# A change to a kernel

A Trainium2 kernel in raw Bass. Each change is traced through the code before it is run; then its result is given, and at the end why.

## The inputs

From the reference program:

~~~python
D_MODEL = 1024
BATCH = 1
SEQ = 256
DEPTH = 2
N_HEADS = 16
HEAD_DIM = D_MODEL // N_HEADS
ATTN_W = N_HEADS * HEAD_DIM
DIL_PAIRS = ((128, 1), (512, 4), (2048, 16))
N_DIL = len(DIL_PAIRS)
BLOCK = 128
KV_RANK = 256
N_IDX_HEADS = 8
IDX_DIM = 64
TOPK_MAX = 256
N_MEM = 256
N_CROSS_HEADS = 4
CROSS_HEAD_DIM = 64
CROSS_WIDTH = N_CROSS_HEADS * CROSS_HEAD_DIM
REL_BUCKETS = 32
REL_MAX_DIST = 2048
D_FF_DENSE = 2816
N_EXPERTS = 8
TOP_K_EXPERTS = 2
D_FF_EXPERT = 3584
RMS_EPS = 1e-6
NEG_INF = -1e30
A_IN = N_DIL * ATTN_W + 2 * ATTN_W + CROSS_WIDTH
B_IN = ATTN_W + KV_RANK + N_IDX_HEADS * IDX_DIM + IDX_DIM + N_IDX_HEADS + CROSS_WIDTH
OUT_IN = ATTN_W + CROSS_WIDTH
N_EVEN = (DEPTH + 1) // 2
N_ODD = DEPTH // 2
kernel_name = "hybrid_dilated_dsa_moe_decoder"
_drawn_inputs = setup_inputs
def setup_inputs(seed: int = 0) -> dict:
    key = jax.random.key(seed)
    ks = iter(jax.random.split(key, 32))
    nrm = lambda shape, fan_in: jax.random.normal(next(ks), shape, jnp.float32) * (fan_in ** -0.5)
    gain = lambda shape: 1.0 + 0.02 * jax.random.normal(next(ks), shape, jnp.float32)
    D = D_MODEL
    return {
        "x": jax.random.normal(next(ks), (BATCH, SEQ, D), jnp.float32),
        "mem": jax.random.normal(next(ks), (BATCH, N_MEM, D), jnp.float32),
        "rel_bias": 0.2 * jax.random.normal(next(ks), (REL_BUCKETS, N_HEADS), jnp.float32),
        "mem_norm": gain((D,)),
        "final_norm": gain((D,)),
        "mixer_norm": gain((DEPTH, D)),
        "ffn_norm": gain((DEPTH, D)),
        "w_mem_kv": nrm((DEPTH, D, 2 * CROSS_WIDTH), D),
        "w_out": nrm((DEPTH, OUT_IN, D), OUT_IN),
        "even_w_in": nrm((N_EVEN, D, A_IN), D),
        "even_w_gate": nrm((N_EVEN, D, D_FF_DENSE), D),
        "even_w_up": nrm((N_EVEN, D, D_FF_DENSE), D),
        "even_w_down": nrm((N_EVEN, D_FF_DENSE, D), D_FF_DENSE),
        "odd_w_in": nrm((N_ODD, D, B_IN), D),
        "odd_kv_norm": gain((N_ODD, KV_RANK)),
        "odd_w_uk": nrm((N_ODD, KV_RANK, N_HEADS, HEAD_DIM), KV_RANK),
        "odd_w_uv": nrm((N_ODD, KV_RANK, N_HEADS, HEAD_DIM), KV_RANK),
        "odd_w_router": nrm((N_ODD, D, N_EXPERTS), D),
        "odd_w_gate": nrm((N_ODD, N_EXPERTS, D, D_FF_EXPERT), D),
        "odd_w_up": nrm((N_ODD, N_EXPERTS, D, D_FF_EXPERT), D),
        "odd_w_down": nrm((N_ODD, N_EXPERTS, D_FF_EXPERT, D), D_FF_EXPERT),
    }
def setup_inputs(seed=0):
    import zlib
    import numpy as np
    out = dict(_drawn_inputs(seed))
    spreads = {}
    factors = {'mem_norm': 4.842, 'final_norm': 2.879, 'odd_kv_norm': 3.261}
    for name, (base, spread) in spreads.items():
        noise = np.random.default_rng([zlib.crc32(name.encode()), seed]).standard_normal(out[name].shape)
        drawn = base * np.exp(spread * noise) if base else spread * noise
        out[name] = __import__('jax').numpy.asarray(drawn.astype(out[name].dtype))
    for name, factor in factors.items():
        out[name] = (out[name] * factor).astype(out[name].dtype)
    return out
~~~

## The kernel

This version passes the check below. Parts that the changes do not touch are left out, as marked.

~~~python
import math
from contextlib import ExitStack
import numpy as np
import concourse.bass as bass
from concourse import mybir
F32 = mybir.dt.float32
F32R = mybir.dt.float32r
I32 = mybir.dt.int32
U32 = mybir.dt.uint32
ALU = mybir.AluOpType
ACT = mybir.ActivationFunctionType
P = 128
D = 1024
DC = D // P
SEQ = 256
TT = SEQ // P
HEADS, HD = 16, 64
PAIRS = HEADS // 2
# ... lines 19 to 28 left out
RC = RANK // P
# ... lines 30 to 34 left out
FE = 3584
WIDE = 1024
NT = -(-FE // WIDE)
FTS = [min(WIDE, FE - WIDE * j) for j in range(NT)]
# ... lines 39 to 47 left out
NARROW = DC * EXPERTS
COPIES = 32
# ... lines 50 to 77 left out
def stage_units(kind, j):
    return FTS[j] // P if kind == "down" else DC * FTS[j] // UNIT
# ... lines 80 to 109 left out
        last, loaded = [None] * SLOTS, [0] * SLOTS
# ... lines 111 to 144 left out
class Pair:
    def __init__(self, l, idx, par, span=None):
        self.l, self.idx, self.par = l, idx, par
        self.span = [idx] if span is None else list(span)
# ... lines 149 to 169 left out
    last = PAIRS // 2 - 3
# ... lines 171 to 179 left out
def build(nc, x, mem, rel_bias, gains, final_norm, consts, w_mem_kv, w_out, even_w_in, even_w_gate,
          even_w_up, even_w_down, odd_w_in, odd_w_uk, odd_w_uv, odd_w_router, odd_w_gate, odd_w_up,
          odd_w_down, out):
    scratch = nc.dram_tensor("bias_rows", [COPIES, HEADS, 384], F32, kind="Internal").ap()
# ... lines 184 to 205 left out
    with ExitStack() as ctx:
# ... lines 207 to 210 left out
        ps = ctx.enter_context(nc.psum_tensor("ps", [P, 8, 512], F32))
# ... lines 212 to 214 left out
        bias = big[:, 9216:13312].rearrange("p (h s) -> p h s", h=HEADS)
# ... lines 216 to 218 left out
        X = sb("X", [P, TT, D])
        XH = sb("XH", [P, TT, D])
        h_two = sb("h_two", [P, DC, 2, SEQ], F32R)
# ... lines 222 to 226 left out
        relb = sb("relb", [BUCKETS, HEADS])
# ... lines 228 to 251 left out
        ebuf = qT[0:HEADS, :, :, :].rearrange("h r b n -> h (r b n)")[:, 0:384]
# ... lines 253 to 275 left out
        g_hi = m_hi[:, 0:4, :].rearrange("p c n -> p (c n)").rearrange("p (c n) -> p c n", c=DC)
        g_lo = m_lo[:, 0:4, :].rearrange("p c n -> p (c n)").rearrange("p (c n) -> p c n", c=DC)
# ... lines 278 to 299 left out
        s_con, s_rel, s_idn, s_gns, s_one = map(sem, ("consts_in", "rel_in", "ident_in", "gains_in", "one_ready"))
        s_x, s_mem = ([sem(f"{n}{t}_in") for t in range(TT)] for n in ("x", "mem"))
        s_e, s_eb, s_scrw, s_bias, s_bm = map(sem, ("rel_rows", "rel_rows_sb", "rows_out", "bias_in", "bias_masked"))
        s_ss, s_ms, s_sd, s_rstd, s_xh, s_ntr, s_nhi, s_nlo = map(
            sem, ("sum_squares", "mean_square", "root", "rstd", "normalised", "norm_turned", "norm_hi", "norm_lo"))
# ... lines 305 to 335 left out
        NORM_MEM, NORM_MIX0, NORM_FFN0, NORM_MIX1, NORM_FFN1, NORM_END = range(6)
# ... lines 337 to 339 left out
        XH_AT = {NORM_MEM: 0, NORM_MIX0: QT, NORM_MIX1: 2 * QT}
        XR = {NORM_MIX0: 0, NORM_FFN0: QT, NORM_MIX1: 2 * QT, NORM_FFN1: 3 * QT}
# ... lines 342 to 348 left out
        def score_columns(pair, hh, t, b0, b1):
            if pair.nbr == 1:
                n0 = SEQ if pair.cross else P
                src = ps[:, hh, (0, n0)[t]:(n0, n0 + SEQ)[t]]
            elif t == 0:
                src = ps[:, hh, b0 * P:b1 * P]
            elif b1 <= 2:
                src = ps[:, (2, 7)[hh], b0 * SEQ:b1 * SEQ]
            else:
                src = ps[:, pair.bank(pair.nbr), hh * SEQ:(hh + 1) * SEQ]
            return src.rearrange("p (b s) -> p b s", b=b1 - b0)
# ... lines 360 to 394 left out
        def _(sp):
            def load(i, first, units, src, n=UNIT):
                prev = [U.previous[u] for u in units]
                if prev[0] is not None:
                    sp.wait_ge(s_lo, along(i, first, [p + 1 for p in prev]))
                slot = U.slot[units[0]]
                dst = raw[slot][:, 0:n].rearrange("p (c n) -> p c n", c=src.shape[1])
                sp.dma_start(dst, src).then_inc(s_raw[slot], 16)
# ... lines 403 to 430 left out
            sp.dma_start(ident, consts[:, C_ID:C_ID + P]).then_inc(s_idn, 16)
# ... lines 432 to 438 left out
            def ffn_load(i, first, ns):
                kind, c0 = FFN[ns[0]]
                c = along(i, first, [FFN[n][1] for n in ns])
                src = ffn_w[kind][:, bass.ds(c, 1), :] if kind == "down" else ffn_w[kind][:, :, bass.ds(c * P, P)]
                load(i, first, [U.at[("ffn", n)] for n in ns], src)
# ... lines 444 to 453 left out
            for half in range(2):
                dst = raw[U.slot[u]].rearrange("p (c n) -> p c n", c=DC)[:, :, half * HD:(half + 1) * HD]
                sp.dma_start(dst, w_in[1][:, :, O_KI:O_KI + HD]).then_inc(s_raw[U.slot[u]], 16)
# ... lines 457 to 462 left out
            def half_load(i, e):
                kind, j, q = ORDER[2 * i]
                if kind == "down":
                    src = expert_w[kind][:, bass.ds(e * (FE // P) + j * WIDE // P + q, 2), :]
                else:
                    n = HALF // FTS[j]
                    src = expert_w[kind][:, bass.ds(e * DC + q * n // 2, n), j * WIDE:j * WIDE + FTS[j]]
                s = ring_slot(i)
                dst = ring[s].rearrange("p (c n) -> p c n", c=src.shape[1])
                sp.dma_start(dst, src).then_inc(s_ring[s], 16)
# ... lines 473 to 505 left out
        def _(pool):
# ... lines 507 to 509 left out
            pool.wait_ge(s_eb, 1)
            pool.wait_ge(s_x[TT - 1], 16)
            src = ebuf.rearrange("h (o j) -> h o j", o=1).broadcast_to([HEADS, COPIES, 384])
            pool.dma_start(scratch.rearrange("p h j -> h p j"), src).then_inc(s_scrw, 16)
            pool.dma_start(con[:, C_MASK:C_HOT], consts[:, C_MASK:C_HOT]).then_inc(s_con, 16)
            pool.wait_ge(s_scrw, 16)
            for p0 in range(0, P, COPIES):
                skew = bass.AP(scratch.tensor, P - 1 - p0, [[HEADS * 384 - 1, COPIES], [384, HEADS], [1, 256]])
# ... lines 518 to 522 left out
                    pool.wait_ge(s_at[0]["probs"], 2 * g - 2)
                for b in range(NBR):
                    m = con[:, C_MASK + b * 256:C_MASK + (b + 1) * 256].rearrange("p (o s) -> p o s", o=1)
                    nc.gpsimd.tensor_tensor(bmp[:, par, :, b, :], bias[:, bass.ds(2 * g, 2), :],
                                            m.broadcast_to([P, 2, 256]), ALU.add).then_inc(s_bm, 1)
            mask_pair(0, 0, True)
            mask_pair(1, 1, True)
            with pool.Fori(1, PAIRS // 2) as i:
                for par in range(2):
                    mask_pair(2 * i + par, par, False)
            for g in range(2):
                for m in range(3):
                    u = U.at[("pair", 1, g, m)]
                    slot, n = U.slot[u], width(pair_at(1, g), m)
                    pool.wait_ge(s_hi, u + 1)
                    nc.gpsimd.tensor_tensor(w_lo[:, slot, 0:n], raw[slot][:, 0:n], w_hi[:, slot, 0:n].bitcast(F32),
                                            ALU.subtract).then_inc(s_plo, 1)
            def save(rows, tile, count):
                pool.dma_start(rows[0:SEQ, :].rearrange("(t p) d -> p t d", p=P), tile[:, :, :]).then_inc(s_saved, 16)
                pool.dma_start(rows[SEQ:SEQ + CAP, :], tile[:, 0, :]).then_inc(s_saved, 16)
            pool.wait_ge(s_xr, QT * 3)
            save(sum_rows, X, 0)
            pool.wait_ge(s_xrow, TT)
            save(token_rows, XH, 2)
            pool.wait_ge(s_saved, 4 * 16)
            pool.sem_inc(s_added, 1)
            pool.wait_ge(s_tab, 1)
            n_pass = pool.value_load(itab[0:1, 0:1], min_val=EXPERTS, max_val=NPASS)
            with pool.Fori(0, n_pass) as p:
                pool.wait_ge(s_y, p + 1)
                pool.wait_ge(s_now, p + 1)
                pool.sem_inc(s_turn, 1)
                pool.indirect_dma_start(sum_rows, bass.IndirectOffsetOnAxis(ap=row_now[:, 0:1], axis=0), ysb, None,
                                        compute_op=ALU.add).then_inc(s_put, 16)
                pool.wait_ge(s_put, 16 * p + 16)
                pool.sem_inc(s_added, 1)
                pool.wait_ge(s_idx, p + 2)
                pool.sem_inc(s_turn, 1)
                pool.indirect_dma_start(picked, None, token_rows,
                                        bass.IndirectOffsetOnAxis(ap=row_next[:, 0:1], axis=0)).then_inc(s_rows, 16)
            pool.wait_ge(s_fgin, 16)
            pool.wait_ge(s_xadd, 3)
            pool.wait_ge(s_qss, 3)
            nc.gpsimd.tensor_tensor(X[:, 1, 0:512], X[:, 1, 0:512], fin_gain[:, 0:512], ALU.mult).then_inc(s_fg, 1)
        @block.tensor
        def _(pe):
            mm, tr = nc.tensor.matmul, nc.tensor.transpose
            def mm3(dst, a, b, start, stop, **kw):
                mm(dst, a[0], b[0], start=start, stop=False, **kw)
                mm(dst, a[0], b[1], start=False, stop=False, **kw)
                return mm(dst, a[1], b[0], start=False, stop=stop, **kw)
            def split(i, first, units, c, n=UNIT):
                pe.wait_ge(s_lo, along(i, first, [u + 1 for u in units]))
                slot = U.slot[units[0]]
                return tuple(w[:, slot, 0:n].rearrange("p (c n) -> p c n", c=c) for w in (w_hi, w_lo))
            def part(pr_, *ix):
                return tuple(a[ix] for a in pr_)
            A_ = slice(None)
            HS, MS, CS = (h_hi, h_lo), (m_hi, m_lo), (c_hi, c_lo)
            def tok(t):
                return slice(t * P, (t + 1) * P)
            def keep_warm(n, bank):
# ... lines 585 to 592 stand in the diff
                        if k in PLAIN:
                            pe.wait_ge(s_xr, XR[k] - 1 + c // (DC // 2))
                        else:
                            pe.wait_ge(s_xh, XH_AT[k] + TT + TT * (c // (DC // 2)))
                    for t in range(TT):
                        last = tr(norm_bank(c)[:, tok(t)], (X if k in PLAIN else XH)[:, t, c * P:(c + 1) * P], ident)
                    last.then_inc(s_ntr, 1)
            def product(dst, w, src, kc, norm=None):
# ... lines 601 to 607 stand in the diff
                n = pair.before() + m
                if not (isinstance(n, int) and n < 2):
                    pe.wait_ge(S["evacuated"], n - 1)
                if pair.l == 0 and m == 0 and norm is None:
                    pe.wait_ge(S["third_read"], PAIRS if pair.cross else pair.g)
                src, kc = (CS, RC) if pair.kind == "odd" and m > 0 else (HS, DC)
                if src is CS:
                    pe.wait_ge(s_clo, RC)
                w = split(pair.idx, pair.span[0], pair.unit(m), kc, width(pair, m))
                product(ps[:, pair.bank(m), 0:SEQ], w, src, kc, norm)
            def turn_values(pair):
                S = s_at[pair.l]
                pe.wait_ge(S["evacuated"], pair.before() + pair.mats)
                for t in range(TT):
                    last = tr(value_bank(pair)[:, tok(t)], vT[:, tok(t)], ident)
                last.then_inc(S["turned_v"], 1)
            def keys(pair):
                return kx[:, pair.l * XPAIRS + pair.gs[0] - PAIRS, :] if pair.cross else kT[:, pair.par, :]
            def scores(pair):
                S = s_at[pair.l]
                pe.wait_ge(S["evacuated"], pair.before() + (1 if pair.cross else pair.nbr + 1))
                pe.wait_ge(S["scores_read"], 2 * pair.g + 1)
                k = keys(pair)
                if pair.nbr == 1:
                    turns = [[(0, 0), (1, 0)]] * 2
                else:
                    turns = [[(1, 2), (0, 0), (0, 1), (0, 2), (1, 0), (1, 1)], [(1, 0), (0, 0), (0, 1), (0, 2), (1, 1), (1, 2)]]
                for i in range(len(turns[0])):
                    for hh in range(2):
                        t, b = turns[hh][i]
                        r = slice(HD * hh, HD * hh + HD)
                        if (hh, b) == (1, 2) and t:
                            pe.wait_ge(S["third_left"], pair.g + 1)
                        last = mm(score_columns(pair, hh, t, b, b + 1)[:, 0, :], qT[r, pair.par, b, tok(t)],
                                  k[r, 0:SEQ if pair.cross or t else P], start=True, stop=True)
                        if (hh, b) == (0, 2) and t:
                            last.then_inc(S["third_left"], 1)
                        if i == len(turns[0]) - 1:
                            last.then_inc(S["scores"], 1)
            def turn_probs(pair, hh):
                S = s_at[pair.l]
                pe.wait_ge(S["probs"], 2 * pair.g + hh + 1)
                pe.wait_ge(S["probsT"], 2 * pair.g + 1 + (hh if one_bank(pair) else 0))
                if pair.kind == "even" and not hh:
                    pe.wait_ge(S["values"], pair.g + 1)
                for a, b in ([(0, 0), (1, 2), (2, 1), (3, 3)] if pair.cross else [(0, 0), (1, 1), (2, 2)]):
                    last = tr(turned(pair, hh)[:, tok(b)], probs(pair, hh)[:, tok(a)], ident)
                last.then_inc(S["probs_turned"], 1)
            def mix(pair):
                S = s_at[pair.l]
                pe.wait_ge(S["probsT"], 2 * pair.g + 3)
                pe.wait_ge(S["mix_lo"], pair.g + 1)
                if not pair.cross:
                    pe.wait_ge(S["values"], pair.g + 1)
                v = (vx[:, pair.l * XPAIRS + pair.gs[0] - PAIRS, :, :] if pair.cross else vN[:, :, :])
                for t in range(TT):
                    for hh in range(2):
                        h = slice(HD * hh, HD * hh + HD)
                        n0 = 0 if pair.cross else P * t
                        last = mm(ps[h, 6, n0:SEQ], v[:, t, h], probs_turned(pair, hh)[:, SEQ * t:SEQ * (t + 1) - n0],
                                  start=(t == 0), stop=(t == TT - 1))
                        if t == TT - 1:
                            last.then_inc(S["mixed"], 1)
            def out_unit(l, ch):
                if ch == 0:
                    pe.wait_ge(s_at[l]["evacuated"], pair_at(l, NPAIR - 1).before() + 1)
                    pe.wait_ge(s_at[l]["scores_read"], 2 * PAIRS + 1)
                    if l == 0:
                        pe.wait_ge(s_at[l]["third_read"], PAIRS)
                    else:
                        pe.wait_ge(s_at[l]["values"], PAIRS)
                pe.wait_ge(s_at[l]["mix_lo"], ch + 2)
                w = split(0, 0, [U.at[("out", l, ch)]], 1)
                for t in range(TT):
                    for hf in range(2):
                        last = mm3(out_banks(t)[:, hf, :], part(MS, A_, ch, tok(t)),
                                   part(w, A_, 0, slice(hf * 512, (hf + 1) * 512)), ch == 0, ch == NPAIR - 1,
                                   skip_group_check=True)
                        if ch == NPAIR - 1 and (t, hf) != (1, 1):
                            last.then_inc(s_row0, 1)
                last.then_inc(s_used, 1)
            def step(now, nxt, aft):
                l = now.l
                def p(*ms):
                    for m in ms:
                        if m < nxt.mats:
                            project(nxt, m)
                if isinstance(now.g, int) and now.g >= LATE:
                    ahead = {LATE: ((), (0,)), LATE + 1: ((1, 2), (3,)), LATE + 2: ((4, 5), (6,))}[now.g]
                    if not now.cross:
                        project(nxt, 0)
                        turn_values(now)
                        project(aft, 0)
                    for hh in range(2):
                        for ch in ahead[hh]:
                            out_unit(l, ch)
                        turn_probs(now, hh)
                    if nxt is not None:
                        scores(nxt)
                    mix(now)
                    return
                p(0)
                if not now.cross:
                    turn_values(now)
                p(1)
                turn_probs(now, 0)
                p(2, 3)
                turn_probs(now, 1)
                scores(nxt)
                p(4)
                mix(now)
            def stream(l, norm=None, behind_queries=None):
                pe.sem_inc(s_at[l]["mixed"], 1)
                pe.sem_inc(s_at[l]["probs_turned"], 1)
                first = pair_at(l, 0)
                for m in range(first.mats):
                    project(first, m, norm if m == 0 else None)
                    if m == 0 and behind_queries is not None:
                        behind_queries()
                if l == 0:
                    pe.wait_ge(s_me, 2 * 2)
                scores(first)
                steps(l, pe, step)
# ... lines 731 to 742 stand in the diff
                if n == 4:
                    pe.wait_ge(s_eb, 1)
                for k in range(2):
                    c = 2 * q + k
                    if l == 0:
                        pe.wait_ge(s_nlo, DC * NORM_MEM + c + 1)
                    for j in range(XPAIRS):
                        mm3(mem_bank(l, 0)[:, j * SEQ:(j + 1) * SEQ], part(w, A_, k, tok(j)), part(MS, A_, c, A_),
                            c == 0 and j == 0, c == DC - 1, skip_group_check=True)
                    for t in range(TT):
# ... lines 753 to 761 stand in the diff
            def ffn_unit(i, first, ns, start=False, stop=False, norm=None):
                kind, c0 = FFN[ns[0]]
                c = along(i, first, [FFN[n][1] for n in ns])
                w = split(i, first, [U.at[("ffn", n)] for n in ns], 1 if kind == "down" else DC)
                par = c0 % 2
                if kind == "down":
                    pe.wait_ge(s_fa, c + 1)
                    for t in range(TT):
                        for hf in range(2):
                            last = mm3(ps[:, 2 * t + hf, :], part((f_hi, f_lo), A_, par, tok(t)),
                                       part(w, A_, 0, slice(hf * 512, (hf + 1) * 512)), start, stop, skip_group_check=True)
                            if stop and (t, hf) != (1, 1):
                                last.then_inc(s_row0, 1)
                    last.then_inc(s_used, 1)
                    return
                if c0 >= 2:
                    pe.wait_ge(s_gs if kind == "gate" else s_us, c - 1)
                bank = (4 if kind == "gate" else 6) + par
                for k in range(DC):
                    if norm is not None:
                        pe.wait_ge(s_nlo, DC * norm + k + 1)
                    mm(ps[:, bank, :], w[0][:, k, :], h_two[:, k, :, :].rearrange("p s n -> p (s n)"),
# ... lines 784 to 789 stand in the diff
            pe.wait_ge(s_diag, 1)
            mm(ps[:, 0, 0:SEQ], ones, diag, start=True, stop=True).then_inc(s_rb, 1)
            for n in range(2, 8):
                ffn_unit(0, 0, [n], start=FFN[n] == ("down", 0))
            span = range(1, FFN_LOOPS)
            with pe.Fori(1, FFN_LOOPS) as i:
                for k in range(6):
                    ffn_unit(i, 1, [2 + 6 * b + k for b in span])
            for n in range(2 + 6 * FFN_LOOPS, len(FFN)):
                ffn_unit(0, 0, [n], stop=FFN[n] == ("down", FC - 1))
            keep_warm(12, 4)
            norm_turn(NORM_MIX1)
            w = split(0, 0, [U.at[("idx", IDX_KEY)]], DC)
            product(ps[:, 2, 0:SEQ], w, HS, DC, NORM_MIX1)
            def narrow(u, sb_count):
                product(ps[0:8, 7, 0:SEQ], split(0, 0, [u], DC, NARROW), HS, DC, NORM_FFN1 if sb_count == 2 else None)
                yield
                pe.wait_ge(s_nar, sb_count)
                for t in range(TT):
                    last = tr(ps[:, 7, 256 + t * 8:256 + (t + 1) * 8], nar[:, tok(t)], ident[0:8, 0:8])
                yield last
            for j in range(4):
                w = split(0, 0, [U.at[("idx", IDX_Q + j)]], DC)
                product(ps[:, 3 + j // 2, (j % 2) * SEQ:(j % 2 + 1) * SEQ], w, HS, DC)
            turning = narrow(U.at[("idx", IDX_W)], 1)
            next(turning)
            def latent(n):
                w = split(0, 0, [U.at[("idx", IDX_C + n)]], 4)
                for t in range(TT):
                    for c in range(4):
                        last = mm3(ps[:, 5 + t, 0:RANK], part(HS, A_, 4 * n + c, tok(t)), part(w, A_, c, A_),
                                   n == 0 and c == 0, n == 1 and c == 3, skip_group_check=True)
                last.then_inc(s_used, 1)
            for h in range(IDX_HEADS):
                if h == 2:
                    next(turning).then_inc(s_wi, 1)
                pe.wait_ge(s_qie, 1 + h // 4)
                if h >= 2:
                    pe.wait_ge(s_rl, h - 1)
                r = slice(HD * (h % 2), HD * (h % 2) + HD)
                mm(ps[:, h % 2, 0:P], qiT[r, h // 2, 0:P], kiT[r, 0:P], start=True, stop=True)
                mm(ps[:, h % 2, P:CAUSAL], qiT[r, h // 2, P:SEQ], kiT[r, :], start=True, stop=True).then_inc(s_isc, 1)
            latent(0)
            latent(1)
            def turn_latent():
                keep_warm(8, 4)
                pe.wait_ge(s_cch, 4)
                for c in range(RC):
                    for t in range(TT):
                        last = tr(ps[:, 2, c * SEQ + t * P:c * SEQ + (t + 1) * P], cN[:, t, c * P:(c + 1) * P], ident)
                last.then_inc(s_ctr, 1)
                keep_warm(8, 4)
            pe.wait_ge(s_rl, IDX_HEADS)
            pe.wait_ge(s_wie, 1)
            stream(1, behind_queries=turn_latent)
            norm_turn(NORM_FFN1)
            turning = narrow(U.at[("router", 0)], 2)
            next(turning)
            next(turning).then_inc(s_lg, 1)
            keep_warm(8, 2)
            pe.wait_ge(s_sl, 1)
            mm(ps[:, 6, 0:8], tri, sel[:, 0, :], start=True, stop=True)
# ... lines 852 to 855 left out
            def gather_first():
# ... lines 857 to 859 left out
                for c in range(DC):
# ... lines 861 to 865 left out
            def gather(p):
                pe.wait_ge(s_rows, 16 * p)
                for c in range(DC):
# ... lines 869 to 888 left out
            def expert_unit(u, p):
# ... lines 890 to 893 left out
                if kind == "down":
# ... lines 895 to 898 left out
                    for hf in range(2):
                        last = mm3(ps[:, 4 + hf, :], (e_hi[:, j % 2, q, :], e_lo[:, j % 2, q, :]),
                                   tuple(a[:, slot, hf * 512:(hf + 1) * 512] for a in (w_hi, w_lo)),
                                   j == 0 and q == 0, j == NT - 1 and q == last_q)
                else:
# ... lines 904 to 906 left out
                    for k in range(2):
                        w = tuple(a[:, slot, k * 512:(k + 1) * 512] for a in (w_hi, w_lo))
                        if FTS[j] == WIDE:
                            last = mm3(ps[:, b0 + k, :], part((g_hi, g_lo), A_, q, A_), w, q == 0, q == last_q)
                        else:
                            last = mm3(ps[:, b0, :], part((g_hi, g_lo), A_, 2 * q + k, A_), w,
# ... lines 913 to 917 left out
                for k in range(FTS[j] // P):
                    last = tr(hidden_banks(j)[:, tok(k)], eh[:, tok(k)], ident)
                last.then_inc(s_ht, 1)
            pe.wait_ge(s_cnt, 1)
            gather_first()
            pe.wait_ge(s_tab, 1)
            n_pass = pe.value_load(itab[0:1, 0:1], min_val=EXPERTS, max_val=NPASS)
            index(0)
            with pe.Fori(0, n_pass) as p:
                for u in range(PASS_UNITS):
                    if u in (0, DC // 2):
                        pe.wait_ge(s_glo, 2 * p + 1 + 2 * u // DC)
                    if u == TURN_AT[0]:
                        pe.wait_ge(s_idx, p + 1)
                    if u in TURN_AT:
                        if u == TURN_AT[2]:
                            pe.wait_ge(s_idx, p + 2)
                        turn_hidden(TURN_AT.index(u), p)
                    if u == INDEX_AT:
                        pe.wait_ge(s_elo, NT * p + 1 + 2)
                        index(p + 1)
                    if u == NEXT_AT:
                        gather(p + 1)
                    expert_unit(u, p)
            combine_last()
        @block.scalar
        def _(act):
            A = nc.scalar.activation
            def hi(i, first, units, n=UNIT):
                slot = U.slot[units[0]]
                act.wait_ge(s_raw[slot], along(i, first, [16 * U.loads[u] for u in units]))
                prev = [U.previous[u] for u in units]
                if prev[0] is not None:
                    act.wait_ge(s_used, along(i, first, [p + 1 for p in prev]))
                nc.scalar.copy(w_hi[:, slot, 0:n], raw[slot][:, 0:n]).then_inc(s_hi, 1)
            def hi_mat(pair, m):
                if pair is not None and not pair.cross and m < pair.mats:
                    hi(pair.idx, pair.span[0], pair.unit(m), width(pair, m))
            def norm_stats(k):
                src = XH if k == NORM_MEM else X
                if k == NORM_MEM:
                    act.wait_ge(s_one, 1)
                    A(small[:, 56:57], small[:, 57:58], ACT.Sqrt)
                elif k == NORM_MIX0:
                    act.wait_ge(s_rstd, 1)
                if k > NORM_MIX0:
                    act.wait_ge(s_con, 16)
                    A(small[:, 56:57], con[:, C_ONES:C_ONES + 1], ACT.Sqrt)
                if k == NORM_END:
                    act.wait_ge(s_xadd, TT)
                for t in range(TT):
                    if t == 1 and k in PLAIN:
                        norm_hi(k)
                    if k <= NORM_MIX0:
                        act.wait_ge((s_mem, s_x)[k][t], 16)
                        A((z, pr)[t][:, 0:D], src[:, t, :], ACT.Square, accum_out=ss[:, t:t + 1]).then_inc(s_ss, 1)
                    else:
                        for hf in range(2):
                            act.wait_ge(s_xr, XR[k] - QT + 2 * t + hf + 1)
                            if k == NORM_FFN1 and (t, hf) == (1, 1):
                                narrow_out(U.at[("router", 0)], 2)
                            q = slice(hf * 512, (hf + 1) * 512)
# ... lines 980 to 992 stand in the diff
                    return
                act.wait_ge(s_used, along(pair.idx, pair.span[0], [u + 1 for u in pair.unit(m)]))
                if pair.gs[0] == NPAIR - 1:
                    act.wait_ge(S["scores"], 2 * (pair.g - 2) + 2)
                elif not (isinstance(pair.g, int) and pair.g < 2):
                    act.wait_ge(S["mixed"], 2 * pair.g - 1)
                if not pair.cross and m == pair.nbr + 1 and not (isinstance(pair.g, int) and pair.g < 1):
                    act.wait_ge(S["turned_v"], pair.g)
                dst = qT[:, pair.par, m, :] if m < pair.nbr else kT[:, pair.par, :] if m == pair.nbr else vT[:, :]
                nc.scalar.copy(dst, ps[:, pair.bank(m), 0:SEQ]).then_inc(S["evacuated"], 1)
            def exps(pair, hh):
                S = s_at[pair.l]
                act.wait_ge(S["max"], 2 * pair.g + hh + 1)
                if pair.kind == "even" and hh:
                    act.wait_ge(S["summed"], 2 * pair.g + 1)
                zv, pv, n0 = views(pair, hh)
                for t, (a, b) in enumerate(((0, n0), (n0, n0 + SEQ))):
                    last = A(pv[:, :, a:b], zv[:, :, a:b], ACT.Exp, bias=nmx[:, hh, t:t + 1], accum_out=den[:, hh, t:t + 1])
                last.then_inc(S["exp"], 1)
            def probsT(pair, hh):
                S = s_at[pair.l]
                act.wait_ge(S["probs_turned"], 2 * pair.g + hh + 2)
                act.wait_ge(S["mixed"], 2 * pair.g + 1)
                n = 512 if pair.cross else CAUSAL
                nc.scalar.copy(probs_turned(pair, hh)[:, 0:n], turned(pair, hh)[:, 0:n]).then_inc(S["probsT"], 1)
            def step(now, nxt, aft):
                S = s_at[now.l]
                def e(m):
                    if now.gs[-1] < LATE:
                        evac(nxt, m)
                    elif not now.cross and m < XPAIRS:
                        evac((nxt, aft)[m], 0)
                def values():
                    if not now.cross:
                        act.wait_ge(S["turned_v"], now.g + 1)
                        nc.scalar.copy(vN[:, :, :].rearrange("p t n -> p (t n)"), value_bank(now)).then_inc(S["values"], 1)
                if now.l == 1:
                    hi_mat(aft, 0)
                exps(now, 0)
                if now.kind == "even":
                    def h(m):
                        hi_mat(aft, m)
                        outs(hi, now, m)
                    e(0)
                    values()
                    h(0)
                    e(1)
                    exps(now, 1)
                    h(1)
                    probsT(now, 0)
                    e(2)
                    h(2)
                    e(3)
                    probsT(now, 1)
                    h(3)
                    e(4)
                    h(4)
                else:
                    exps(now, 1)
                    e(0)
                    values()
                    outs(hi, now, 0)
                    probsT(now, 0)
                    e(1)
                    e(2)
                    probsT(now, 1)
                    outs(hi, now, 1)
                    hi_mat(aft, 1)
                    hi_mat(aft, 2)
                    outs(hi, now, 2)
                act.wait_ge(S["mixed"], 2 * now.g + 3)
                nc.scalar.copy(m_hi[:, bass.ds(now.g, 1), :].rearrange("p o n -> p (o n)"), ps[:, 6, 0:SEQ]).then_inc(S["mix_hi"], 1)
                outs(hi, now, 5)
            def stream(l, done):
                act.sem_inc(s_at[l]["probsT"], 1)
                a, b = pair_at(l, 0), pair_at(l, 1)
                for m in range(done, a.mats):
                    hi_mat(a, m)
                for m in range(a.mats):
                    evac(a, m)
# ... lines 1073 to 1083 stand in the diff
                nc.scalar.copy(kx[:, two, :].rearrange("p j n -> p (j n)"), mem_bank(l, 0)).then_inc(s_me, 1)
                nc.scalar.copy(vx[:, two, :, :], mem_bank(l, 1).rearrange("p (t j n) -> p j t n", t=TT, j=XPAIRS)).then_inc(s_me, 1)
            for n in range(1, 4):
                hi(0, 0, [U.at[("mem", n)]])
            norm_stats(NORM_MIX0)
            for n in range(4, SLOTS):
                hi(0, 0, [U.at[("mem", n)]])
            mem_out(0)
            norm_hi(NORM_MIX0)
            for n in range(SLOTS, 8):
                hi(0, 0, [U.at[("mem", n)]])
            for m in range(3):
                hi_mat(pair_at(0, 0), m)
            mem_out(1)
            act.wait_ge(s_scrw, 16)
            stream(0, 3)
            norm_stats(NORM_FFN0)
            A(small[:, 56:57], con[:, C_ONES:C_ONES + 1], ACT.Silu)
            for n in range(4, SLOTS):
                hi(0, 0, [U.at[("ffn", n)]])
            def half_copy(i, first, ns):
                kind, c0 = FFN[ns[0]]
                if kind == "down":
                    return
                k = int(kind == "up")
                act.wait_ge(s_used, along(i, first, [U.at[("ffn", n)] + 1 for n in ns]))
                if c0:
                    act.wait_ge((s_gs, s_us)[k], along(i, first, [FFN[n][1] for n in ns]))
                nc.scalar.copy(fcp[k], ps[:, (4, 6)[k] + c0 % 2, SEQ:2 * SEQ]).then_inc((s_gc, s_uc)[k], 1)
            def silu(i, first, ns):
                if FFN[ns[0]][0] != "gate":
                    return
                c0 = FFN[ns[0]][1]
                c = along(i, first, [FFN[n][1] for n in ns])
                act.wait_ge(s_gr, c + 1)
                if c0 >= 2:
                    act.wait_ge(s_fh, along(i, first, [2 * FFN[n][1] - 2 for n in ns]))
                A(fsg[:, c0 % 2, :], fgr[:, c0 % 2, :], ACT.Silu).then_inc(s_fs, 1)
            def after_unit(n):
                return U.at[("ffn", n)] + SLOTS
            for n in range(8):
                half_copy(0, 0, [n])
                hi(0, 0, [after_unit(n)])
                silu(0, 0, [n])
            span = range(1, FFN_LOOPS - 1)
            with act.Fori(1, FFN_LOOPS - 1) as i:
                for k in range(6):
                    ns = [2 + 6 * b + k for b in span]
                    half_copy(i, 1, ns)
                    hi(i, 1, [after_unit(n) for n in ns])
                    silu(i, 1, ns)
            for n in range(2 + 6 * (FFN_LOOPS - 1), len(FFN)):
                half_copy(0, 0, [n])
                if n < len(FFN) - 1:
                    hi(0, 0, [after_unit(n)])
                silu(0, 0, [n])
            norm_stats(NORM_MIX1)
            hi(0, 0, [U.at[("idx", IDX_W)]], NARROW)
            norm_hi(NORM_MIX1)
            def narrow_out(u, count):
                act.wait_ge(s_used, u + 1)
                nc.scalar.copy(nar, ps[0:8, 7, 0:SEQ]).then_inc(s_nar, 1)
            act.wait_ge(s_used, U.at[("idx", IDX_KEY)] + 1)
            nc.scalar.copy(kiT[:, :], ps[:, 2, 0:SEQ])
            for j in range(2):
                act.wait_ge(s_used, U.at[("idx", IDX_Q + 2 * j + 1)] + 1)
                nc.scalar.copy(qiT[:, 2 * j:2 * j + 2, :].rearrange("p a n -> p (a n)"), ps[:, 3 + j, :]).then_inc(s_qie, 1)
# ... lines 1151 to 1181 left out
            def expert_hi(u, p):
# ... lines 1183 to 1186 left out
                nc.scalar.copy(w_hi[:, slot, :], ring[s][:, (u % 2) * UNIT:(u % 2 + 1) * UNIT]).then_inc(s_hi, 1)
# ... lines 1188 to 1197 left out
            def gathered(p):
                for c in range(DC):
# ... lines 1200 to 1205 left out
            def hidden_hi(j, p):
                act.wait_ge(s_ht, NT * p + j + 1)
                n = FTS[j]
                nc.scalar.copy(e_hi[:, j % 2, :, :].rearrange("p k n -> p (k n)")[:, 0:n],
# ... lines 1210 to 1258 left out
        def _(dve):
            V = nc.vector
            def rest(dst, src, lead):
                return V.tensor_tensor(dst, src, lead.bitcast(F32), ALU.subtract)
# ... lines 1263 to 1269 left out
            def lo_mat(pair, m):
                if pair is not None and not pair.cross and m < pair.mats:
                    lo(pair.idx, pair.span[0], pair.unit(m), width(pair, m))
            def rest_scaled(dst, src, gain, lead):
                return V.scalar_tensor_tensor(out=dst, in0=src, scalar=gain, in1=lead.bitcast(F32),
# ... lines 1275 to 1279 left out
            def norm_rows(k):
                src = XH if k == NORM_MEM else X
                if k <= NORM_MIX0:
                    dve.wait_ge(s_ss, TT * (k + 1))
                    V.tensor_scalar(ms, ss, 1.0 / D, EPS, ALU.mult, ALU.add).then_inc(s_ms, 1)
                else:
                    n = TT * (NORM_MIX0 + 1) + QT * (k - NORM_FFN0)
                    dve.wait_ge(s_ss, n + 3)
                    V.tensor_scalar(fma, qss[:, :, 0], 1.0 / D, EPS, ALU.mult, ALU.add).then_inc(s_nma, 1)
                    dve.wait_ge(s_nma, k - NORM_MIX0)
# ... lines 1290 to 1295 left out
                if k == NORM_MIX0:
                    dve.wait_ge(s_ntr, DC)
                for hf in range(2):
                    q = slice(hf * 512, (hf + 1) * 512)
                    for t in range(TT):
                        V.tensor_scalar(XH[:, t, q], src[:, t, q], rstd[:, t:t + 1], None, ALU.mult).then_inc(s_xh, 1)
            def norm_lo(k):
                hi_, lo_ = (m_hi, m_lo) if k == NORM_MEM else (h_hi, h_lo)
                for c in range(DC):
                    dve.wait_ge(s_nhi, DC * k + c + 1)
                    rest_scaled(lo_[:, c, :], norm_bank(c), gn[:, GCOL[k] + c:GCOL[k] + c + 1],
                                hi_[:, c, :]).then_inc(s_nlo, 1)
            def read_scores(pair, hh, t, b0, b1):
                zv, pv, n0 = views(pair, hh)
                dst = zv[:, b0:b1, (0, n0)[t]:(n0, n0 + SEQ)[t]]
                src = score_columns(pair, hh, t, b0, b1)
                if pair.cross:
                    return V.tensor_scalar(dst, src, SCALE, None, ALU.mult)
                cols = slice(P, SEQ) if t == 0 else slice(0, SEQ)
                add = bmp[:, pair.par, hh, b0:b1, cols] if pair.l == 0 else bias[:, bass.ds(2 * pair.g + hh, 1), cols]
                return V.scalar_tensor_tensor(out=dst, in0=src, scalar=SCALE, in1=add, op0=ALU.mult, op1=ALU.add)
# ... lines 1317 to 1336 left out
            def head_probs(pair, hh):
# ... lines 1338 to 1342 left out
                src = pv[:, 0, :]
                if pair.nbr == NBR:
# ... lines 1345 to 1350 left out
                    src = tmp[:, :]
# ... lines 1352 to 1354 left out
                for t, (a, b) in enumerate(((0, n0), (n0, n0 + SEQ))):
                    last = V.tensor_scalar(probs(pair, hh)[:, a:b], src[:, a:b], rden[:, hh, t:t + 1], None, ALU.mult)
                last.then_inc(S["probs"], 1)
            def step(now, nxt, aft):
# ... lines 1359 to 1370 left out
                else:
                    head_probs(now, 1)
                    outs(lo_now, now, 0)
                    if now.cross and nxt is not None:
# ... lines 1375 to 1380 left out
                if nxt is not None and not now.cross:
                    head_scores(nxt)
                if nxt is not None and now.l == 1:
# ... lines 1384 to 1415 left out
            norm_rows(NORM_MEM)
            lo(0, 0, [U.at[("mem", 0)]])
            norm_lo(NORM_MEM)
            for n in range(1, 4):
                lo(0, 0, [U.at[("mem", n)]])
            norm_rows(NORM_MIX0)
            for n in range(4, SLOTS):
                lo(0, 0, [U.at[("mem", n)]])
            norm_lo(NORM_MIX0)
# ... lines 1425 to 1627 left out
            def summed(a, add, b, into):
                junk = tmp[:, junks[0]:junks[0] + 8]
                junks[0] += 8
                return V.scalar_tensor_tensor(out=junk, in0=a, scalar=1.0 if add is None else add, in1=b,
                                              op0=ALU.mult if add is None else ALU.add, op1=ALU.mult, accum_out=into)
# ... lines 1633 to 1648 left out
            def gathered(p):
                for c in range(DC):
# ... lines 1651 to 1759 left out
~~~

## The check

Each version is built for the chip and then run in the instruction-level simulator with its race detector on. The run must end, and the outputs must be finite and agree with the reference within bounds. A version can fail by a data race, a semaphore race, a deadlock, NaN or inf, wrong values, a read of memory that it has not written, or a refusal by the build. The simulator fills memory that was never written with NaN and refuses most reads of bytes that still belong to an earlier tile. The race detector takes semaphore waits and drains, with what follows from them, as order. Queue order serves between TensorE's matmuls and transposes, except in the row-tile case below; on another engine it does not order a compute instruction's write after an earlier compute instruction's read, whatever the distance. It also counts as data races, when nothing orders them, two engines on one PSUM bank and 32-partition quadrant, reads included; two matmuls from different row tiles of one tiling mode into one bank and quadrant; and two Pool instructions in which different Q7 cores both read or both write the same 16 partitions, the cores being counted from each operand's start partition. A wait on an engine's compute instruction covers its earlier compute instructions. Most reads of SBUF or PSUM bytes last written under another tensor's name are refused, padding included.

## Change 1, to the kernel above

~~~diff
--- before.py
+++ after.py
@@ -585,8 +585,8 @@
                 two = h_two[:, 0, :, :].rearrange("p s n -> p (s n)")
                 for _ in range(n):
                     mm(ps[:, bank, :], h_hi[:, 0, 0:P], two, start=True, stop=True)
-            def norm_turn(k):
-                for c in range(DC):
+            def norm_turn(k, chunks=range(4)):
+                for c in chunks:
                     if DC * k + c >= 4:
                         pe.wait_ge(s_nlo, DC * k + c - 3)
                     if c % (DC // 2) == 0:
@@ -601,7 +601,9 @@
                 for c in range(kc):
                     if norm is not None:
                         pe.wait_ge(s_nlo, DC * norm + c + 1)
-                    last = mm3(dst, part(w, A_, c, A_), part(src, A_, c, A_), c == 0, c == kc - 1)
+                    last = mm3(dst, part(w, A_, c, A_), part(src, A_, c, A_), c == 0, c == kc - 1, skip_group_check=True)
+                    if norm not in (None, NORM_MIX0) and c + 4 < DC:
+                        norm_turn(norm, [c + 4])
                 last.then_inc(s_used, 1)
             def project(pair, m, norm=None):
                 S = s_at[pair.l]
@@ -731,12 +733,12 @@
                 for ch in range(LATE, NPAIR):
                     out_unit(l, ch)
             pe.wait_ge(s_one, 2)
-            for _ in range(8):
+            for _ in range(10):
                 mm(ps[:, 3, 0:SEQ], zq[:, 0:P], zq[:, 0:SEQ], start=True, stop=True)
+            pe.wait_ge(s_idn, 16)
+            norm_turn(NORM_MEM)
             pe.wait_ge(s_rel, 32)
             mm(ps[0:HEADS, 2, 0:384], relb[:, :], con[0:BUCKETS, C_HOT:C_HOT + 384], start=True, stop=True).then_inc(s_e, 1)
-            pe.wait_ge(s_idn, 16)
-            norm_turn(NORM_MEM)
             for n in range(8):
                 l, q = n // 4, n % 4
                 w = split(0, 0, [U.at[("mem", n)]], 2)
@@ -753,9 +755,11 @@
                         last = mm3(mem_bank(l, 1)[:, t * SEQ:(t + 1) * SEQ], part(MS, A_, c, tok(t)),
                                    part(w, A_, k, slice(XPAIRS * P, 2 * XPAIRS * P)),
                                    c == 0 and t == 0, c == DC - 1, skip_group_check=True)
+                    if n == 0:
+                        norm_turn(NORM_MEM, [2 * c + 4, 2 * c + 5])
                 last.then_inc(s_used, 1)
-                if n == 3:
-                    norm_turn(NORM_MIX0)
+                if n in (3, 4):
+                    norm_turn(NORM_MIX0, range(4 * (n - 3), 4 * (n - 3) + 4))
             pe.wait_ge(s_me, 2)
             stream(0, NORM_MIX0)
             norm_turn(NORM_FFN0)
@@ -784,6 +788,8 @@
                        start=k == 0, stop=k == DC - 1, skip_group_check=True)
                     last = mm(ps[:, bank, 0:SEQ], w[1][:, k, :], h_hi[:, k, :], start=False, stop=k == DC - 1,
                               skip_group_check=True)
+                    if norm is not None and k + 4 < DC:
+                        norm_turn(norm, [k + 4])
                 last.then_inc(s_used, 1)
             ffn_unit(0, 0, [0], norm=NORM_FFN0)
             ffn_unit(0, 0, [1])
@@ -980,13 +986,15 @@
                             A((z, pr)[t][:, q], src[:, t, q], ACT.Square, accum_out=qss[:, t, hf:hf + 1]).then_inc(s_ss, 1)
                 act.wait_ge(s_ms, k + 1)
                 A(sd, ms, ACT.Sqrt).then_inc(s_sd, 1)
-            def norm_hi(k):
+            def norm_hi(k, behind=None):
                 act.wait_ge(s_gns, 16)
                 dst = m_hi if k == NORM_MEM else h_hi
                 for c in range(DC):
                     act.wait_ge(s_ntr, DC * k + c + 1)
                     A(dst[:, c, :], norm_bank(c), ACT.Copy,
                       scale=gn[:, GCOL[k] + c:GCOL[k] + c + 1]).then_inc(s_nhi, 1)
+                    if behind is not None:
+                        behind(c)
             def evac(pair, m):
                 S = s_at[pair.l]
                 if pair is None or m >= pair.mats:
@@ -1073,11 +1081,12 @@
                     if l == 0:
                         hi_mat(b, m)
                 steps(l, act, step)
+            def ebuf_copy():
+                act.wait_ge(s_e, 1)
+                nc.scalar.copy(ebuf, ps[0:HEADS, 2, 0:384]).then_inc(s_eb, 1)
             norm_stats(NORM_MEM)
-            act.wait_ge(s_e, 1)
-            nc.scalar.copy(ebuf, ps[0:HEADS, 2, 0:384]).then_inc(s_eb, 1)
             hi(0, 0, [U.at[("mem", 0)]])
-            norm_hi(NORM_MEM)
+            norm_hi(NORM_MEM, lambda c: c == 3 and ebuf_copy())
             def mem_out(l):
                 act.wait_ge(s_used, U.at[("mem", 4 * l + 3)] + 1)
                 two = slice(XPAIRS * l, XPAIRS * (l + 1))
~~~

### Trace

1. Hunks in order.
   - `norm_turn` gains `chunks=range(4)`. It touches `norm_bank(c)`, `s_ntr`, `s_nlo`, `s_xh` and `s_xr`.
   - `product` gains `skip_group_check=True` and, for a norm other than `NORM_MIX0`, turns chunk c+4.
   - PE prologue: 10 warm matmuls to bank 3 instead of 8. `s_idn` and `norm_turn(NORM_MEM)` now precede the bank 2 matmul that raises `s_e`.
   - Memory loop: at n=0, chunks 4..7 are turned. The `NORM_MIX0` turns are split between n=3 and n=4.
   - `ffn_unit` turns chunk k+4 when it has a norm.
   - ACT `norm_hi` gains a `behind` hook. The copy of bank 2 into `ebuf` moves behind chunk 3 of `NORM_MEM`.

2. Is every chunk turned exactly once, in order?
   - MEM: the default gives 0..3. At n=0, q=0, `c = 2 * q + k` is 0 and then 1, so `[2 * c + 4, 2 * c + 5]` gives [4,5] and [6,7].
   - MIX0: `range(0,4)` at n=3 and `range(4,8)` at n=4. `stream(0, NORM_MIX0)` adds none, because of `norm not in (None, NORM_MIX0)`.
   - FFN0: 0..3, then `ffn_unit(0, 0, [0], norm=NORM_FFN0)` adds 4..7 at k=0..3.
   - MIX1: 0..3, then the key product adds 4..7.
   - FFN1: 0..3, then `narrow(..., 2)` passes `NORM_FFN1` and adds 4..7. The first `narrow` passes None.
   - `s_ntr` therefore rises by 8 per norm in the old chunk order, and ACT's `DC * k + c + 1` still names the right chunk.

3. Do the waits inside the interleaves close on themselves?
   - In `product` at chunk c, PE waits `s_nlo >= DC*norm + c + 1`. Turning c+4 waits `DC*k + (c+4) - 3`, the same value. The first trip for MIX1 gives 25 and 25. At c=3 both are 28. At c=4 the turned chunk supplies ntr 29, which feeds nhi 29 and nlo 29. No cycle.
   - MEM: after c=0, chunk 4 waits nlo 1 and chunk 5 waits nlo 2. Chunk 1 was turned in the first four, so 2 arrives. After c=1, chunks 6 and 7 wait 3 and 4, which come from chunks 2 and 3.
   - Chunk 4 also waits `s_xh` at 0+2+2=4, which DVE raises in `norm_rows(NORM_MEM)` with no PE dependency.

4. Does the moved `ebuf` copy deadlock? ACT does chunks 0..3, then waits `s_e` 1. PE issues four turns, waits `s_rel` 32, then runs the bank 2 matmul with `.then_inc(s_e, 1)`. Neither the turns nor that matmul needs ACT past chunk 3, since the first four MEM turns have no `s_nlo` wait. ACT then continues to ntr 5. PE reaches it after `split` of mem 0, whose `hi` precedes `norm_hi` and whose `lo` precedes `norm_lo(NORM_MEM)` on DVE. Closed.

5. Does the copy now meet another PE write of bank 2? In the old order the copy came before every `norm_hi`, so it preceded even mem n=0. Now it may overlap mem n=0..3, and `mem_bank`'s body is left out.
   - `if n == 4: pe.wait_ge(s_eb, 1)` guards the second layer's banks, which places bank 2 there.
   - ACT reads `mem_bank(0, ...)` in `mem_out(0)` while PE writes `mem_bank(1, ...)`, so the two sets need to be disjoint.
   - `scores(first)`, which writes banks 2 and 7, waits `s_me` 4, while projections wait only 2. This also fits bank 2 in the second set.
   - The turns do not use bank 2: the passing code issued them straight after the bank 2 matmul with no `s_eb` wait, beside ACT's copy.
   The printed evidence points to no conflict, short of the definition itself.

6. `norm_bank` is also left out. Do interleaved transposes clear `has_written` of an open group? The Trainium skill's PSUM page says that `first_mm` clears bits over the whole 2 KiB bank in the quadrants written. A shared bank would therefore give wrong sums.
   - In the kernel above, `product(ps[:, 2, 0:SEQ], ..., NORM_MIX1)`, gate bank 4 and router bank 7 all start at c=0, when only nlo of chunk 0 is required. ACT and DVE are then still reading the norm banks of chunks 1..7. A shared bank would have been a PSUM conflict there, so 2, 4 and 7 are not norm banks.
   - Memory banks of layer 0 started the same way under MEM, and those of layer 1 ran beside the MIX0 reads.
   Every group now interleaved uses a bank outside the rotation. The new `skip_group_check` changes no start or stop flag.

7. MIX0 across n=3 and n=4. Chunks 0..3 wait nlo 5..8, already met at c=7. Chunk 4 waits nlo 9 after n=4, and n=4 needs `s_lo` of mem 4. DVE does `for n in range(4, SLOTS)` before `norm_lo(NORM_MIX0)`, and ACT does the same before `norm_hi`.
   Is SLOTS above 4? `after_unit` runs `hi` up to the last-but-one FFN unit plus SLOTS, and the next explicit `hi` is `IDX_W`, used after the key and four Q units. That gives SLOTS=6, so mem 4 and 5 are ready. ACT's `mem_out(0)` needs only the use of mem 3. `norm_hi` chunk 4 needs ntr 13, raised after n=4. No cycle.

8. XH reuse: DVE waits `s_ntr` DC before `norm_rows(NORM_MIX0)` overwrites it. Eight is reached after chunk 7 of MEM, turned at n=0. PE at n=0 needs only mem 0, so the `lo` of mem 1..3 ahead on DVE does not block it.

9. Weights needed before chunk 4, for the three later norms.
   - FFN0: ACT runs `norm_hi` inside `norm_stats(NORM_FFN0)`, and unit 0 must already have its `hi`. The printed loop after it starts at n=4, so units 0..3 came earlier.
   - MIX1: the key's `hi` comes from `after_unit`, ahead of `norm_stats(NORM_MIX1)`.
   - FFN1: `narrow_out` sits inside `norm_stats` right after `norm_hi` and waits for use of the router unit, so its `hi` is earlier.
   - DVE's `lo` placement for these three units lies in lines left out. A `lo` placed behind the matching `norm_lo` would now deadlock. The printed MEM and MIX0 pieces of DVE mirror ACT's order, but this stays the open point.

10. Remaining reads and writes.
   - `ebuf` lies in `qT`. Pool waits `s_eb` before its DMA, and ACT waits `s_scrw` before `stream(0, 3)` writes `qT`.
   - `ident` is waited for before its first use.
   - `norm_hi` rewriting `h_hi[c]` follows ntr of chunk c, which covers all earlier PE readers, the `keep_warm` ones included.
   - PLAIN turns of chunk 4 wait `s_xr` at XR[k], as before.
   - The 32-row bank 2 matmul shares no bank with its neighbours, so no row tiles meet.
   - The local `last` in `norm_turn` does not disturb the caller's `last.then_inc(s_used, 1)`, so `s_used` still rides on a product matmul.

11. Weighing. Chunk counts, rotation waits and bank separation all close on printed lines. The riskiest new access is the later copy of bank 2 beside the memory products, closed by `pe.wait_ge(s_eb, 1)` at n=4. What remains is a possible deadlock through unseen DVE order in the FFN0, MIX1 and FFN1 phases, with no printed line pointing to it. The forecast is that the version passes.

Verdict before the run: it passes the check (chance of passing: 83 in 100).

### Result

The version passed the check. It also gave the right result on a Trainium2 chip.

## Why change 1 passed

A near version deadlocked:

~~~text
DeadlockException: Deadlock detected!
simulate(): machine quiescent with 17 timeline(s) still parked — deadlock:
  core 0 I-10486: parked on SemWait { wait: SyncWait { sync_type: semaphore, id: 155, ant_name: Some("probs0"), wait_mode: sem_ge_reg, wait_value: None, wait_reg: Some("Pool_tmp_1574") }, receive_overhead_ns: 8 }
  core 0 I-1730: parked on SemWait { wait: SyncWait { sync_type: semaphore, id: 141, ant_name: Some("unit_lo"), wait_mode: sem_ge_imm, wait_value: Some(2), wait_reg: None }, receive_overhead_ns: 12 }
[cut]
~~~

From that version to this one:

~~~diff
--- before.py
+++ after.py
@@ -756,6 +756,6 @@
                                    part(w, A_, k, slice(XPAIRS * P, 2 * XPAIRS * P)),
                                    c == 0 and t == 0, c == DC - 1, skip_group_check=True)
-                    if l == 0 and c + 4 < DC:
-                        norm_turn(NORM_MEM, [c + 4])
+                    if n == 0:
+                        norm_turn(NORM_MEM, [2 * c + 4, 2 * c + 5])
                 last.then_inc(s_used, 1)
                 if n in (3, 4):
~~~

The pass could most easily have broken in the memory loop. PE now turns only chunks 0..3 of `NORM_MEM` first, and DVE runs `lo` of mem 0, then all eight chunks of `norm_lo(NORM_MEM)`, then `lo` of mem 1. ACT likewise puts `norm_hi(NORM_MEM, ...)` before `hi` of mem 1. Chunks 4..7 must therefore be turned before PE waits for mem 1. `if n == 0: norm_turn(NORM_MEM, [2 * c + 4, 2 * c + 5])` does this: c=0 gives 4 and 5, c=1 gives 6 and 7. Their waits, `s_nlo` 1, 2, 3 and 4, need only the four chunks already turned.

The near version turned only `c + 4`: chunks 4 and 5 in unit 0, chunks 6 and 7 not before unit 1. Unit 1's `split` waits for `unit_lo` 2. DVE cannot reach that increment until chunk 6 has passed ACT and `norm_lo`, which needs the turn behind PE's wait. The message shows I-1730 parked on `unit_lo` at 2, the value that wait needs; the parked ACT and DVE waits are likely among the cut lines. The rule comes from the code: each engine's stream is in order, so a turn must precede any PE wait that depends on it.

The trace in hindsight. Steps 2, 3 and 8 decided it: all four late turns fall in unit 0, with waits 1..4, and PE there needs only mem 0. Step 8 comes nearest to the near version's fault but never says that mem 1 is queued behind all eight chunks.

Step 6 is false in "still reading the norm banks of chunks 1..7". The old turn of chunk 7 waited `DC * k + 4`, so chunks 0..3 had been read and only 4..7 could remain; its bank argument survives if the rotation is four banks. Step 5's "Now it may overlap mem n=0..3" is too wide: the copy precedes chunk 4 in ACT's `norm_hi`, and `lo` of mem 1 follows all eight chunks of `norm_lo(NORM_MEM)`, so PE's `split` of mem 1 already comes after the copy and only n=0 can overlap it. Step 9's "right after `norm_hi`" is false: the (1, 0) Square lies between.

Steps 5, 6, 7 and 9 rested on left-out lines (`mem_bank`, `norm_bank`, SLOTS, DVE's `lo` order). The pass settles their doubts on deadlock, sums and bank conflicts in the simulator; the chip run shows right values.

To carry over. When a producer's steps are spread into a consumer loop, check for each deferred step whether the loop first waits for something that the other engines issue only after consuming that step; here all `NORM_MEM` turns had to precede the wait for mem 1.
